# A change to a kernel

A Trainium2 kernel in raw Bass. Each change is traced through the code before it is run; then its result is given, and at the end why.

## The inputs

From the reference program:

~~~python
D_MODEL = 1024
BATCH = 1
SEQ = 128
DEPTH = 2
DEC_BATCH = 1
DEC_SEQ = 1024
PAST_LEN = 128
GRID_W = 64
N_RET_LAYERS = (DEPTH + 1) // 2
N_ATT_LAYERS = DEPTH // 2
HY_W = D_MODEL // 2
HY_EMB = 33
HY_BANDS = (HY_EMB - 1) // 2
HY_FF = 64
HY_TARGET = 1e-2
HY_FAST = 0.3
HY_SLOW = 1.5
RET_W = D_MODEL // 2
RET_HEADS = 4
RET_HEAD_DIM = RET_W // RET_HEADS
RET_CHUNK = 128
DIFF_HEADS = 8
DIFF_HEAD_DIM = D_MODEL // (2 * DIFF_HEADS)
Q_BLOCK = 128
ROPE_BASE = 10000.0
N_EXPERTS = 16
EC_FACTOR = 2
EXPERT_FF = 1024
EVEN_IN = 3 * HY_W + 4 * RET_W
EPS = 1e-6
kernel_name = "hyena_retnet_diffattn_ec_diffusion_step"
~~~

The reference program's inputs, by name, type and shape:

~~~text
x_prompt: float32 [1, 128, 1024]
x_sample: float32 [1, 1024, 1024]
state_ret: float32 [1, 1, 2, 4, 128, 128]
cache_k: float32 [1, 1, 128, 8, 128]
cache_v: float32 [1, 1, 128, 8, 128]
c: float32 [1, 1024]
c_ctx: float32 [1024]
w_mod: float32 [2, 1024, 6144]
b_mod: float32 [2, 6144]
norm1_g: float32 [2, 1024]
norm2_g: float32 [2, 1024]
w_in_even: float32 [1, 1024, 3584]
hy_short_w: float32 [1, 3, 1536]
hy_short_b: float32 [1, 1536]
hy_f1_w: float32 [1, 33, 64]
hy_f1_b: float32 [1, 64]
hy_freq1: float32 [1, 64]
hy_f2_w: float32 [1, 64, 64]
hy_f2_b: float32 [1, 64]
hy_freq2: float32 [1, 64]
hy_f3_w: float32 [1, 64, 2048]
hy_bias: float32 [1, 2, 512]
ret_decay: float32 [1, 2, 4]
w_out_even: float32 [1, 1024, 1024]
w_in_odd: float32 [1, 1024, 3072]
lam_q1: float32 [1, 64]
lam_k1: float32 [1, 64]
lam_q2: float32 [1, 64]
lam_k2: float32 [1, 64]
subln_g: float32 [1, 128]
w_out_odd: float32 [1, 1024, 1024]
moe_router: float32 [2, 1024, 16]
moe_wg: float32 [2, 16, 1024, 1024]
moe_wu: float32 [2, 16, 1024, 1024]
moe_wd: float32 [2, 16, 1024, 1024]
final_g: float32 [1024]
~~~

## The kernel

This version passes the check below. Parts that the changes do not touch are left out, as marked.

~~~python
from contextlib import ExitStack
import itertools
import math
import numpy as np
import concourse.bass as bass
from concourse import mybir
ALU = mybir.AluOpType
ACT = mybir.ActivationFunctionType
AX = mybir.AxisListType
F32 = mybir.dt.float32
I32 = mybir.dt.int32
U32 = mybir.dt.uint32
P = 128
D = 1024
DK = D // P
LAT, CTX = 1024, 128
NT = LAT + CTX
T = NT // P
# ... lines 19 to 21 left out
NE = 16
CAPL, CAPC = 2 * LAT // NE, 2 * CTX // NE
CAP = CAPL + CAPC
EPS = 1e-6
# ... lines 26 to 30 left out
def tables():
# ... lines 32 to 70 left out
    small = np.zeros((P, 16))
# ... lines 72 to 78 left out
    t["pick"] = i[:, None] % 32 == np.arange(NE)[None, :]
# ... lines 80 to 89 left out
def build(nc, a, out, tab):
    with ExitStack() as ctx:
        def sb(name, shape, dt=F32):
            return ctx.enter_context(nc.sbuf_tensor(name, shape, dt))
        made = {}
# ... lines 95 to 111 stand in the diff
                   "a.kt": ("r.kt", T), "a.s": ("r.stmm", 16), "a.t": ("r.sc", T), "a.pv": ("h.x", 8),
                   "a.ckT": ("r.ktev", T), "a.tev": ("r.oev", T), "a.e": ("h.vtev", 24), "h.xt": ("f.h3", 36), "h.cx": ("f.abs", 36), "h.cs": ("f.acc", 18), "f.f3w": ("f.ones", 1),
                   "h.Y": ("f.taps", 36), "h.uw": ("f.dftmm", 18), "h.yc": ("f.sum", 2), "h.xh": ("f.fold", 2),
                   "h.cxev": ("p.u", 12), "h.ycev": ("f.arg", 2), "h.yev": ("f.sin", 2), "h.u0b": ("f.hb", 16),
                   "a.cs": ("c.colT", 2), "a.cnm": ("c.cols", 2), "a.ce": ("c.scond", 1), "a.ca": ("mod.zero", 1),
                   "a.ct": ("mod.rows", 24), "a.ctev": ("mod.rowev", 24), "a.cv_mm": ("mod.cols", 24),
                   "a.con": ("mod.colev", 24), "a.cvar": ("f.h12", 2), "a.cstd": ("r.da", 7),
                   "a.nm": ("r.sm", T), "a.a": ("r.qf", 8), "a.oev": ("r.on", T), "a.var": ("r.var", 1)}
        def common(name):
            head, _, tail = name.partition(".")
# ... lines 122 to 128 stand in the diff
                made[name] = ctx.enter_context(nc.semaphore(name))
            return made[name]
        ahead = {"e.dn": 1, "e.to": 1, "e.rows": 1, "e.hid": 1, "e.scattered": 1}
        def at(name, value):
            base, off, name = common(name)
            return s(base), value + off + ahead.get(name, 0)
        ring = sb("ring", [P, NS, U])
        hT = sb("hT", [P, DK * NT])
        yT = sb("yT", [P, DK * NT])
        big = sb("big", [P, 2 * T * D])
        misc = sb("misc", [P, 2048])
        ident = sb("ident_sb", [P, P])
        colA = sb("colA", [P, P])
        colB = sb("colB", [P, 80])
        modc = sb("modc", [P, 2, 48, 2])
        amul = sb("amul", [P, 2, 2, 8, 2])
        scond = sb("scond", [P, 8, 2])
        tmp16 = sb("tmp16", [P, 8, 2])
        small = sb("small_sb", [P, 16])
        stat = sb("stat", [P, 3, T])
        cdft = sb("cdft", [P, 4, P])
        fcol = sb("fcol", [64, 4])
        dk = sb("dk", [P, 5, 8])
        kdec = sb("kdec", [P, 2, 4])
# ... lines 153 to 158 stand in the diff
        ps = ctx.enter_context(nc.psum_tensor("ps", [P, 8, 512], F32))
        def bank(b, n=1):
            return ps[:, b:b + n, :].rearrange("p b n -> p (b n)")
        xd = nc.dram_tensor("x_res", [LAT, D], F32, kind="Internal").ap()
        xcd = nc.dram_tensor("x_res_ctx", [CTX, D], F32, kind="Internal").ap()
        xn_d = nc.dram_tensor("x_normed", [LAT, D], F32, kind="Internal").ap()
# ... lines 165 to 167 left out
        aftd = nc.dram_tensor("aff_t", [NE, LAT], F32, kind="Internal").ap()
# ... lines 169 to 201 left out
        hTv = hT[:, :].rearrange("p (k t) -> p k t", k=DK)
        yTv = yT[:, :].rearrange("p (k t) -> p k t", k=DK)
        X = big[:, 0:T * D].rearrange("p (t d) -> p t d", t=T)
        XN = big[:, T * D:2 * T * D].rearrange("p (t d) -> p t d", t=T)
# ... lines 206 to 292 left out
        aff = yT[:, 0:144].rearrange("p (t e) -> p t e", t=T)
        affm = yT[:, 144:288].rearrange("p (t e) -> p t e", t=T)
        affT = yT[0:NE, 512:512 + NT]
# ... lines 296 to 302 left out
        iota = yT[:, 1920:2048]
        outT = yT[:, 3456:4480].rearrange("p (k c) -> p k c", k=8)
        onehot = yT[:, 4480:5504].rearrange("p (t n) -> p t n", t=8)
        ctxb = yT[:, 5504:7552].rearrange("p (e n) -> p e n", e=NE)
# ... lines 307 to 318 stand in the diff
            start_plan += [("sine", i, 0), ("mod", next(mods), 0)]
        for o in range(2):
            for j in range(2 * T):
# ... lines 322 to 324 left out
            start_plan.append(("sum", o, 0))
# ... lines 326 to 329 left out
        assert next(mods, None) is None
        even_jobs = ([(even_units[g], "N", t) for t in sum(at_first, ()) for g in range(2)]
                     + [(even_units[2], "T", c) for c in range(4)] + [(even_units[3], "T", c) for c in range(4)]
                     + [(even_units[4 + c // 4], "T", c % 4) for c in range(12)])
        odd_jobs = ([(odd_units[0], "N", t) for t in sum(by_three, ())]
# ... lines 335 to 362 left out
        def _(sp):
# ... lines 364 to 376 left out
            def experts(l):
                base = exp_units[l]
# ... lines 379 to 417 left out
        def _(pool):
            def ld(dst, src, name):
                pool.dma_start(dst, src).then_inc(s(name), 16)
# ... lines 421 to 473 left out
            def hyena():
# ... lines 475 to 495 left out
                for i in range(8):
                    if i < 7:
                        context(i + 1)
                    if 2 <= i < 6:
# ... lines 500 to 502 left out
                        ld(zT[1][:, i - 2, :], ud[8 + i - 2], "h.u2")
            hyena()
            def after_mixer(l):
# ... lines 506 to 511 stand in the diff
                            continue
                        pool.wait_ge(*at(f"o{l}.x", 2 * (t + 1)))
                        pool.dma_start(xd[t * P:(t + 1) * P, :], X[:, t, :]).then_inc(s(f"o{l}.x_out"), 16)
# ... lines 515 to 522 stand in the diff
                    for t in tiles:
                        if t == 8:
                            continue
                        pool.wait_ge(*at(f"n2{l}.xn", t + 1))
                        pool.dma_start(xn_d[t * P:(t + 1) * P, :], XN[:, t, :]).then_inc(s(f"o{l}.xn_out"), 16)
            def experts(l):
                m = f"e{l}."
                pool.wait_ge(*at(m + "affT", 2))
                pool.dma_start(aftd, affT[:, 0:LAT]).then_inc(s(m + "aft_out"), 16)
# ... lines 532 to 562 left out
            pool.wait_ge(*at("e0.xctx", 2))
            pool.dma_start(xcd, X[:, 8, :]).then_inc(s("x8.stored"), 16)
# ... lines 565 to 587 left out
            def norm_head(ch, h):
                pool.wait_ge(*at("a.var", h + 1))
# ... lines 590 to 614 left out
            for t in range(T):
                pool.wait_ge(*at("z.y", t + 1))
                dst = out[1][0, t * P:(t + 1) * P, :] if t < 8 else out[0][0]
                pool.dma_start(dst, XN[:, t, :]).then_inc(s("out"), 16)
# ... lines 619 to 621 left out
        def _(pe):
            pe.sem_inc(s("e.to"), ahead["e.to"])
            mm = nc.tensor.matmul
            tr = nc.tensor.transpose
            pe.wait_ge(*at("c.rows", 16 * 9))
            pe.wait_ge(*at("c.ident", 16))
            tr(ps[:, 0, 0:P], big[:, 0:P], ident[:, :]).then_inc(s("c.colT"), 1)
            tr(ps[:, 1, 0:73], big[0:73, P:2 * P], ident[0:73, 0:73]).then_inc(s("c.colT"), 1)
# ... lines 630 to 639 left out
            pe.wait_ge(*at("c.small", 32))
# ... lines 641 to 658 left out
            def sums(o):
# ... lines 660 to 662 left out
                i.then_inc(s("f.sum"), 1)
            for kind, o, j in start_plan:
# ... lines 665 to 681 left out
                elif kind == "dft":
# ... lines 683 to 694 left out
                    for half in range(2):
                        out_ = ps[:, b + half, :]
                        if j == 8:
                            i = mm(out_, cdft[:, half, :], FS[:, 8, half, :], start=True, stop=True)
                        elif j % 2 == 0:
                            for n in range(2):
                                i = mm(out_, fwd_even[f][:, 2 * half + n, kt * P:(kt + 1) * P],
                                       FS[:, 2 * half + n, f, :], start=n == 0, stop=n == 1)
                        else:
                            k = 2 * half + kt
                            for n in range(4):
                                i = mm(out_, fwd_odd[f][:, n, k * P:(k + 1) * P], FS[:, 4 + n, f, :],
# ... lines 707 to 725 stand in the diff
                if j >= 2:
                    pe.wait_ge(*at(p + "ev", j - 1))
                b = 3 * (j % 2)
                w = slot(n).rearrange("p (k n) -> p k n", k=DK)
                for k in range(DK):
                    if kind == "T":
                        for g in range(3):
                            i = mm(ps[:, b + g, 0:384], w[:, k, c * P:(c + 1) * P],
                                   hTv[:, k, g * 384:(g + 1) * 384], start=k == 0, stop=k == DK - 1)
                    else:
                        i = mm(ps[:, b, :], hTv[:, k, c * P:(c + 1) * P], w[:, k, :],
                               start=k == 0, stop=k == DK - 1)
                i.then_inc(s(p + "mm"), 1)
            def norm_project(p, groups, pj, jobs, per, behind={}):
                tiles = sum(groups, ())
                for j, t in enumerate(tiles):
                    pe.wait_ge(*at(p + "xn", j + 1))
                    if j >= 2:
                        pe.wait_ge(*at(p + "evA", j - 1))
                        pe.wait_ge(*at(p + "evD", j - 1))
                    for c in range(DK):
                        i = tr(ps[:, 4 + 2 * (j % 2) + c // 4, (c % 4) * P:(c % 4 + 1) * P],
                               XN[:, t, c * P:(c + 1) * P], ident[:, :])
                        if c % 4 == 3:
                            i.then_inc(s(p + ("tA", "tD")[c // 4]), 1)
                    if j:
                        pe.wait_ge(*at(p + "evA", j))
                        pe.wait_ge(*at(p + "evD", j))
                        for g in range(per):
                            job(pj, jobs, per * (j - 1) + g)
                pe.wait_ge(*at(p + "evA", T))
                pe.wait_ge(*at(p + "evD", T))
# ... lines 758 to 781 left out
            def forward(i):
# ... lines 783 to 800 left out
                ins.then_inc(s("h.cx"), 1)
# ... lines 802 to 865 left out
            def hyena():
                def back(i):
# ... lines 868 to 872 left out
                    mm(ps[:, 6, 0:P], specc[:, i % 2, 1, :], cdft[:, 3, :], start=False, stop=True).then_inc(s("h.yc"), 1)
# ... lines 874 to 907 left out
            def gate_part(l, j, b=7):
                g, half = j // 2, j % 2
                if b == 7 and j:
                    pe.wait_ge(*at(f"o{l}.gev", j))
                for c in range(4):
                    i = mm(ps[:, b, c * P:(c + 1) * P], modc[:, l, 16 + 4 * half + c, g:g + 1].to_broadcast([P, P]),
                           ident[:, :], start=True, stop=True)
                i.then_inc(s(f"o{l}.g"), 1)
            def out_part(l, j, ks, first, last):
                n = (oute_units, outo_units)[l][j % 2]
                landed(pe, n)
                w = slot(n).rearrange("p (k n) -> p k n", k=DK)
                for k in ks:
                    i = mm(ps[:, j % 4, :], yTv[:, k, (j // 2) * P:(j // 2 + 1) * P], w[:, k, :],
# ... lines 922 to 948 stand in the diff
                           pick.rearrange("p (o e) -> p o e", o=1).to_broadcast([P, 8, NE]), start=True, stop=True)
                i.then_inc(s(m + "lg"), 1)
                pe.wait_ge(*at(m + "aff", 1))
                for t in range(T):
                    i = tr(ps[0:NE, 1 + t // 4, (t % 4) * P:(t % 4 + 1) * P], aff[:, t, :], ident[:, :])
                    if t in (3, 7, 8):
                        i.then_inc(s(m + "at"), 1)
                def all_rows(e):
                    return ident[0:NE, e:e + 1].to_broadcast([NE, P])
                pe.wait_ge(*at(m + "affT", 2))
                for h in range(2):
                    i = mm(ps[:, 5 + h, :], all_rows(0), affT[:, 512 * h:512 * h + 512], start=True, stop=True)
                i.then_inc(s(m + "cast"), 1)
                pe.wait_ge(*at(m + "affT", 3))
                for e in range(NE):
                    i = mm(ps[:, e // 4, (e % 4) * P:(e % 4 + 1) * P], all_rows(e), affT[:, LAT:NT],
                           start=True, stop=True)
                    if e % 4 == 3:
                        i.then_inc(s(m + "cb"), 1)
# ... lines 968 to 976 left out
                def context_in(g, ks, bk):
                    e0, n = ctx_groups[g]
# ... lines 979 to 982 left out
                    i.then_inc(s(m + "cx"), 1)
# ... lines 984 to 997 left out
                for e in range(NE):
# ... lines 999 to 1002 left out
                    for f in range(8):
# ... lines 1004 to 1020 left out
                        if f == 7 and not more:
# ... lines 1022 to 1025 left out
                            i.then_inc(s(m + "c0"), 1)
# ... lines 1027 to 1070 left out
                for half in range(2):
                    pe.wait_ge(*at(m + "c1ev", half + 1))
                    hs = slice(512 * half, 512 * half + 512)
                    mm(ps[:, 3 + half, :], gcT[:, 0, :], octr[:, 0, hs], start=True, stop=False)
                    mm(ps[:, 3 + half, :], gcT[:, 1, :], octr[:, 1, hs], start=False, stop=True).then_inc(s(m + "cm"), 1)
                pe.wait_ge(*at(m + "rows", NE))
# ... lines 1077 to 1113 left out
            def attention():
# ... lines 1115 to 1117 left out
                def scores(n, m):
# ... lines 1119 to 1129 left out
                    mm(ps[:, 3 * m + 2, 0:P], own, ckT[near, h, :],
                       start=True, stop=True, tile_position=(64 * m, 0)).then_inc(s("a.s"), 1)
                def turn(src, before, nt, first=True, ninth=True, oev=None):
# ... lines 1133 to 1140 left out
                    if ninth and nt == 9:
                        pe.wait_ge(*at("a.tev", before + 1))
                        tr(ps[:, 6, 0:P], src(8), ident[:, :]).then_inc(s("a.t"), 1)
# ... lines 1144 to 1180 left out
                for j in (2, 3):
                    pe.wait_ge(*at("o1.gev", j - 1))
# ... lines 1183 to 1185 left out
                pe.wait_ge(*at("a.tev", head_tev[-1]))
            pe.wait_ge(*at("f.spec", 18))
            pe.wait_ge(*at("mod.colev", len(mod_units)))
            norm_project("n10.", at_first, "p.", even_jobs, 2)
# ... lines 1190 to 1203 stand in the diff
            act.sem_inc(s("e.dn"), ahead["e.dn"])
            A = nc.scalar.activation
            def give_back(n):
                act.sem_inc(s(f"slot{n % NS}_free"), 1)
# ... lines 1208 to 1210 left out
            for kind, o, j in start_plan:
# ... lines 1212 to 1219 left out
                elif kind == "mod":
# ... lines 1221 to 1224 left out
                    A(mrow[o % 2], ps[:, 6, :], ACT.Copy).then_inc(s("mod.rowev"), 1)
            def norm(p, l, n, x_ready, groups=by_three, rows=None):
                def columns(js):
                    for j in js:
                        t = groups[j // 3][j % 3]
                        act.wait_ge(*at(p + "tA", j + 1))
                        g = int(t == 8)
                        for c in range(4):
                            i = A(hTv[:, c, t * P:(t + 1) * P], ps[:, 2 * (j % 4) if rows is None else 4 + 2 * (j % 2), c * P:(c + 1) * P],
                                  ACT.Identity, scale=amul[:, l, n, c, g:g + 1], bias=modc[:, l, 24 * n + c, g:g + 1])
                        i.then_inc(s(p + "evA"), 1)
                if rows is not None:
                    for k, tiles in enumerate(groups):
                        for t in tiles:
                            act.wait_ge(*x_ready(t))
                            A(XN[:, t, :], X[:, t, :], ACT.Square, accum_out=stat[:, 0, t:t + 1]).then_inc(s(p + "ssq"), 1)
                        act.wait_ge(*at(p + "var", k + 1))
                        A(stat[:, 2, tiles[0]:tiles[0] + 3], stat[:, 1, tiles[0]:tiles[0] + 3], ACT.Sqrt
                          ).then_inc(s(p + "std"), 1)
                        if k == 0:
                            columns(range(2))
                    for j in range(2, T):
                        rows(j - 2)
                        columns((j,))
                    rows(T - 2)
                    rows(T - 1)
                    return
                for k, tiles in enumerate(groups):
# ... lines 1253 to 1265 stand in the diff
                act.wait_ge(*at("r.d", 2))
                A(dk[:, 3, :], dk[:, 1, :], ACT.Ln).then_inc(s("r.da"), 1)
                act.wait_ge(*at("r.d", 3))
                A(cdec[:, :], dk[:, 0, :], ACT.Exp, scale=float(P)).then_inc(s("r.da"), 1)
# ... lines 1270 to 1313 left out
            def turned(i):
                for u, n in enumerate((512, 512, P)):
                    act.wait_ge(*at("h.vt", 3 * i + u + 1))
                    if u == 0 and i >= 6:
                        act.wait_ge(*at("h.x", i - 3))
                        act.wait_ge(*at("h.cx", i - 3))
                    A(vt[i][:, 512 * u:512 * u + n], ps[:, 6 + u % 2, 0:n], ACT.Copy).then_inc(s("h.vtev"), 1)
# ... lines 1321 to 1329 left out
            def context(i):
                act.wait_ge(*at("h.cx", i + 1))
                if i >= 2:
                    act.wait_ge(*at("h.cs", i - 1))
                A(xcev[:, i % 2], ps[:, 7, 0:2 * P].rearrange("p (f c) -> p f c", f=2), ACT.Copy).then_inc(s("h.cxev"), 1)
            def retention():
                for t in range(T):
                    act.wait_ge(*at("r.kt", t + 1))
                    A(ktok[:, t, :], ps[:, 6 + t % 2, :], ACT.Copy).then_inc(s("r.ktev"), 1)
                for c in range(T):
                    act.wait_ge(*at("r.o", c + 1))
                    act.wait_ge(*at("r.vd", min(9 + c + 1, 16)))
                    A(vtok[:, c, :], ps[:, 4 + c % 2, :], ACT.Copy).then_inc(s("r.oev"), 1)
                act.wait_ge(*at("r.var", 1))
                A(gstf[:, 108:144], gstf[:, 108:144], ACT.Sqrt).then_inc(s("r.std"), 1)
                turned(0)
                context(0)
                for t in range(T):
                    act.wait_ge(*at("r.ot", t + 1))
                    A(yTv[:, 4:8, t * P:(t + 1) * P], ps[:, 6 + t % 2, :].rearrange("p (h n) -> p h n", h=RH),
                      ACT.Copy).then_inc(s("r.otev"), 1)
            def hyena():
                def convolved(i):
# ... lines 1353 to 1355 left out
                    A(dst[:, LAT:NT], ps[:, 6, 0:P], ACT.Copy).then_inc(s("h.ycev"), 1)
                    act.wait_ge(*at("h.y", i + 1))
                    A(dst[:, 0:LAT].rearrange("p (m r) -> p r m", r=4),
                      ps[:, 4:6, :].rearrange("p b (r m) -> p (b r) m", r=2), ACT.Copy).then_inc(s("h.yev"), 1)
# ... lines 1360 to 1370 left out
            def gate_rows(l):
                for g in range(2):
                    for half in range(2):
                        act.wait_ge(*at(f"o{l}.g", 2 * g + half + 1))
                        A(grow[:, g, half * 512:(half + 1) * 512], ps[:, 4 + half if l else 7, :], ACT.Copy
                          ).then_inc(s(f"o{l}.gev"), 1)
# ... lines 1377 to 1385 stand in the diff
                    act.wait_ge(*at(m + "at", g + 1))
                    w = 512 if g < 2 else P
                    A(affT[:, 512 * g:512 * g + w], ps[0:NE, 1 + g, 0:w], ACT.Copy).then_inc(s(m + "affT"), 1)
                for g in range(4):
                    act.wait_ge(*at(m + "cb", g + 1))
                    A(ctxb[:, 4 * g:4 * g + 4, :], ps[:, g, :].rearrange("p (e n) -> p e n", e=4), ACT.Copy
                      ).then_inc(s(m + "cbev"), 1)
                def found_out(e):
                    act.wait_ge(*at(m + "fr", e + 1))
                    A(found_rows, ps[:, 7, 0:P], ACT.Copy).then_inc(s(m + "frev"), 1)
                def context_in(g, ks, bk, n_done):
                    e0, n = ctx_groups[g]
                    w = n * CAPC
                    act.wait_ge(*at(m + "cx", n_done + 1))
                    for j, k in enumerate(ks):
                        i = A(xc[:, e0:e0 + n, k, :], ps[:, bk, j * w:(j + 1) * w].rearrange("p (e c) -> p e c", e=n),
# ... lines 1402 to 1405 left out
                for e in range(NE):
# ... lines 1407 to 1420 left out
                    if e == NE - 1:
                        act.wait_ge(*at(m + "c0", 1))
                        A(gcT, ps[:, 7, 0:2 * P].rearrange("p (g n) -> p g n", g=2), ACT.Copy).then_inc(s(m + "c0ev"), 1)
                        for h in range(2):
                            A(octr[:, 0, 512 * h:512 * h + 512], ps[:, h, :], ACT.Copy).then_inc(s(m + "c0ev"), 1)
                    act.wait_ge(*at(m + "to", e))
                    for d in range(8):
# ... lines 1428 to 1430 left out
                        A(outT[:, d, :], ps[:, 3 + d % 2, 0:CAPL], ACT.Copy,
                          scale=modc[:, l, 40 + d, 0:1])
                        A(oc[:, d, CAPC * e:CAPC * e + CAPC], ps[:, 3 + d % 2, CAPL:CAP], ACT.Copy,
                          scale=modc[:, l, 40 + d, 1:2]).then_inc(s(m + "dn"), 1)
                for h in range(2):
                    act.wait_ge(*at(m + "c1", h + 1))
                    A(octr[:, 1, 512 * h:512 * h + 512], ps[:, h, :], ACT.Copy).then_inc(s(m + "c1ev"), 1)
            def context_exps():
                landed(act, ctx_unit)
                act.wait_ge(*at("a.cnm", 2))
                for m in range(2):
                    for h in range(AH):
                        i = A(cxe[:, m, h, :], ps[:, 1 + 3 * m + h // 4, (h % 4) * P:(h % 4 + 1) * P], ACT.Exp,
                              bias=cxnm[:, m, h:h + 1], accum_out=cxsum[:, m, h:h + 1])
# ... lines 1445 to 1450 left out
            def kept_keys():
                act.wait_ge(*at("a.kt", 1))
                for g in range(2):
                    A(kcrow[:, g * 512:(g + 1) * 512], ps[:, 6 + g, :], ACT.Copy).then_inc(s("a.kctx"), 1)
# ... lines 1455 to 1460 left out
            def context_root():
                act.wait_ge(*at("a.cvar", 1))
                A(cxstd, cxvar, ACT.Sqrt).then_inc(s("a.cstd"), 1)
            def context_out():
                act.wait_ge(*at("a.ct", 2))
                for g in range(2):
                    A(yTv[:, 4 * g:4 * g + 4, LAT:NT], ps[:, 6 + g, :].rearrange("p (h n) -> p h n", h=4), ACT.Copy,
                      scale=lamc[:, 6:7]).then_inc(s("a.ctev"), 1)
            def attention():
                def exps(n):
# ... lines 1471 to 1474 left out
                    for m in range(2):
                        act.wait_ge(*at("a.nm", 2 * n + m + 1))
                        c = (n % 4) * 8
                        A(eb[:, n % 2, m, 0:w], bank(3 * m, 3)[:, 0:w], ACT.Exp,
                          bias=gstf[:, c + 2 + m:c + 3 + m], accum_out=gstf[:, c + 4 + m:c + 5 + m]
                          ).then_inc(s("a.e"), 1)
                def evacuate(dst, before, nt, **kw):
                    for g in range((nt + 3) // 4):
                        w = min(512, nt * P - 512 * g)
                        act.wait_ge(*at("a.t", before + g + 1))
                        A(dst(512 * g, w), ps[:, 6 + g % 2, 0:w], ACT.Copy, **kw).then_inc(s("a.tev"), 1)
# ... lines 1486 to 1488 left out
                for n, (h, q) in enumerate(steps):
# ... lines 1490 to 1495 left out
                    if q == head_step and h:
                        evacuate(lambda o, w: yTv[:, h - 1, o:o + w], done, 8, scale=lamc[:, 6:7])
                        done = head_tev[h - 1]
                gate_rows(1)
                evacuate(lambda o, w: yTv[:, AH - 1, o:o + w], done, 8, scale=lamc[:, 6:7])
            act.wait_ge(*at("f.dftmm", 18))
            norm("n10.", 0, 0, lambda t: at(f"x{t}.landed", 16), at_first, even_rows)
            decays()
            for j in range(18, len(even_jobs)):
# ... lines 1505 to 1511 stand in the diff
            behind = {26: (context_exps,), 27: (kept_keys,), 28: (context_turned,), 30: (cached_keys, context_root),
                      31: (context_out,)}
            for j in range(T, len(odd_jobs)):
                odd_job(j)
# ... lines 1516 to 1522 stand in the diff
        def _(dve):
            ts, tt, stt = nc.vector.tensor_scalar, nc.vector.tensor_tensor, nc.vector.scalar_tensor_tensor
            cp, rec, ms = nc.vector.tensor_copy, nc.vector.reciprocal, nc.vector.memset
# ... lines 1526 to 1544 left out
            def sine_layer(i):
# ... lines 1546 to 1553 left out
                ts(harg, harg, 3.1415925, -3.1415925, ALU.min, ALU.max).then_inc(s("f.arg"), 1)
# ... lines 1555 to 1572 left out
            for kind, o, j in start_plan:
# ... lines 1574 to 1588 left out
                elif kind == "sum":
                    add_taps(o, 8)
                    first_taps(8)
                    dve.wait_ge(*at("f.sum", o + 1))
                    ch(ts(facc, ps[:, 4:6, :], EPS, None, ALU.add))
                    rec(facc, facc).then_inc(s("f.fold"), 1)
# ... lines 1595 to 1634 left out
            def rstd(p, k, tiles):
                sl = slice(tiles[0], tiles[0] + 3)
                dve.wait_ge(*at(p + "ssq", 3 * (k + 1)))
                ts(stat[:, 1, sl], stat[:, 0, sl], 1.0 / D, EPS, ALU.mult, ALU.add).then_inc(s(p + "var"), 1)
                dve.wait_ge(*at(p + "std", k + 1))
                ch(rec(stat[:, 1, sl], stat[:, 2, sl]))
            def normed(p, k, tiles):
                rstd(p, k, tiles)
                for t in tiles:
                    ts(XN[:, t, :], X[:, t, :], stat[:, 1, t:t + 1], None, ALU.mult).then_inc(s(p + "xn"), 1)
            def norm(p, l, n, groups=by_three, begin=0, early=False):
                def columns(js):
                    for j in js:
                        t = groups[j // 3][j % 3]
                        dve.wait_ge(*at(p + "tD", j + 1))
                        g = int(t == 8)
                        for c in range(4, 8):
                            i = ts(hTv[:, c, t * P:(t + 1) * P],
                                   ps[:, 5 + 2 * (j % 2) if early else 2 * (j % 4) + 1, (c - 4) * P:(c - 3) * P],
                                   amul[:, l, n, c, g:g + 1], modc[:, l, 24 * n + c, g:g + 1], ALU.mult, ALU.add)
                        i.then_inc(s(p + "evD"), 1)
                if early:
                    normed(p, 0, groups[0])
                    columns(range(2))
                    normed(p, 1, groups[1])
                    normed(p, 2, groups[2])
                    columns(range(2, T))
                    return
                for k in range(begin, 2):
                    normed(p, k, groups[k])
                columns(range(3))
                normed(p, 2, groups[2])
                columns(range(3, T))
            heads = lambda x: x.rearrange("p (h n) -> p h n", h=RH)
            def decays():
                dve.wait_ge(*at("r.tab", 16 * 6))
                dve.wait_ge(*at("c.small", 32))
# ... lines 1672 to 1677 left out
                ts(dk[:, 4, :], dk[:, 1, :], -1.0, None, ALU.add).then_inc(s("r.d"), 1)
# ... lines 1679 to 1686 left out
                for d in range(2):
                    ts(kdec[:, d, :], dk[:, 0, 4 * d:4 * d + 4], small[:, d:d + 1], None, ALU.mult)
                    for h in range(RH):
                        lg = dk[:, 0, 4 * d + h:4 * d + h + 1]
# ... lines 1691 to 1716 left out
            def retention():
# ... lines 1718 to 1780 left out
                ts(gstf[:, 108:144], gmv[:, :, 1], EPS, None, ALU.add).then_inc(s("r.var"), 1)
                dve.wait_ge(*at("r.std", 1))
# ... lines 1783 to 1790 left out
            def hyena():
# ... lines 1792 to 1829 left out
                def sums(i):
                    y2, g = yb[i % 2].rearrange("p (g e f c) -> p g e f c", g=2, e=2, f=2), spec[i % 3]
                    dve.wait_ge(*at("h.cx", min(i + 2, 8)))
# ... lines 1833 to 1844 left out
                for i in range(8):
                    item(i)
                    sums(i)
                    if i >= 2:
# ... lines 1849 to 1854 stand in the diff
                for t in range(T):
                    g = int(t == 8)
                    dve.wait_ge(*at(f"x{t}.landed", 16 * (2 + 2 * l if t < 8 else 2 + l)))
                    for half in range(2):
                        hs = slice(512 * half, 512 * half + 512)
# ... lines 1860 to 1871 stand in the diff
                wide = lambda x: x.rearrange("p (t o) -> p t o", o=1).to_broadcast([P, T, NE])
                ch(nc.vector.tensor_reduce(rowmax[:, 0, :], lg, AX.X, ALU.max))
                tt(affm, lg, wide(rowmax[:, 0, :]), ALU.subtract).then_inc(s(m + "sub"), 1)
                dve.wait_ge(*at(m + "exp", 1))
                ch(nc.vector.tensor_reduce(rowmax[:, 1, :], affm, AX.X, ALU.add))
                ch(rec(rowmax[:, 1, :], rowmax[:, 1, :]))
                tt(aff, affm, wide(rowmax[:, 1, :]), ALU.mult).then_inc(s(m + "aff"), 1)
                dve.wait_ge(*at(m + "aff", 1))
                for b in range(2):
                    cp(tg[:, b, :, 0], small[:, 2:10])
                ch(ms(cnt, 0.0))
                def column(b, e):
                    ch(cp(tg[:, b, :, 1:2], aff[:, 0:8, e:e + 1]))
                def rank_tile(row, b, t):
                    mine = tg[:, b, t, 1:2]
                    t0 = P * t
                    if t0:
                        ch.raised(ts(junk[:, 0:t0], row[:, 0:t0], mine, 0.0, ALU.is_ge, ALU.add,
                                     accum_out=cnt[:, t, 0:1]))
                    ch.raised(ts(junk[:, t0:LAT], row[:, t0:LAT], mine, 0.0, ALU.is_gt, ALU.add,
                                 accum_out=cnt[:, t, 1:2]))
                    ch(stt(eqjunk, row[:, t0:t0 + P], mine, lower, ALU.is_equal, ALU.mult,
                           accum_out=cnt[:, t, 2:3]))
                def finish_rank(n):
                    nc.vector.tensor_reduce(rank, cnt, AX.X, ALU.add).then_inc(s(m + "ranked"), 1)
# ... lines 1897 to 1905 left out
                def context_ranks(g):
                    e0, n = ctx_groups[g]
# ... lines 1908 to 1923 left out
                def columns_in(e):
# ... lines 1925 to 1928 left out
                    for bk in range(2):
                        dve.wait_ge(*at(m + "ti", 2 * e + bk + 1))
# ... lines 1931 to 1934 left out
                dve.wait_ge(*at(m + "cast", 1))
# ... lines 1936 to 1946 left out
                for e in range(NE):
# ... lines 1948 to 1971 left out
                    ts(orow[e % 2], bank(5, 2), gate[:, e % 2, 0:1], None, ALU.mult).then_inc(s(m + "rows"), 1)
                for half in range(2):
                    hs = slice(512 * half, 512 * half + 512)
                    dve.wait_ge(*at(m + "cm", half + 1))
                    tt(X[:, 8, hs], X[:, 8, hs], ps[:, 3 + half, :], ALU.add).then_inc(s(m + "xctx"), 1)
# ... lines 1977 to 1989 left out
            def context_attention():
                landed(dve, ctx_unit)
                dve.wait_ge(*at("a.cs", 1))
                for m in range(2):
                    nc.vector.tensor_reduce(cxnm[:, m, :], ps[:, 1 + 3 * m:3 + 3 * m, :].rearrange("p b (h k) -> p (b h) k", h=4),
                                            AX.X, ALU.max, negate=True).then_inc(s("a.cnm"), 1)
# ... lines 1996 to 2011 left out
                ts(cxvar, cxssq, 1.0 / P, EPS, ALU.mult, ALU.add).then_inc(s("a.cvar"), 1)
# ... lines 2013 to 2016 left out
            def attention():
# ... lines 2018 to 2025 left out
                def mix(n):
# ... lines 2027 to 2032 left out
                    e0, e1 = eb[:, n % 2, 0, 0:w], eb[:, n % 2, 1, 0:w]
                    stt(e0, e1, gstf[:, c + 7:c + 8], e0, ALU.mult, ALU.add).then_inc(s("a.a"), 1)
# ... lines 2035 to 2037 left out
                for n, (h, q) in enumerate(steps):
# ... lines 2039 to 2049 left out
                    ts(o[:, q, :], ps[:, 7, 0:P], gstf[:, r:r + 1], None, ALU.mult).then_inc(s("a.oev"), 1)
                    dve.wait_ge(*at("a.oev", n + 1))
                    ch(stt(junk2, o[:, q, :], 1.0, o[:, q, :], ALU.mult, ALU.mult, accum_out=gstf[:, 36 + q:37 + q]))
                    if q == 7:
                        if h:
                            dve.wait_ge(*at("a.on", h))
                        ch(ts(gstf[:, 48:56], gstf[:, 36:44], 1.0 / P, EPS, ALU.mult, ALU.add))
                        ts(gstf[:, 60:68].bitcast(I32), gstf[:, 48:56].bitcast(I32), 1, None, ALU.arith_shift_right
                           ).then_inc(s("a.var"), 1)
                        dve.wait_ge(*at("a.var", h + 1))
                dve.wait_ge(*at("a.on", AH))
            norm("n10.", 0, 0, at_first, early=True)
            decays()
            short_conv()
            retention()
            hyena()
# ... lines 2066 to 2079 stand in the diff
                rstd("z.", k, tiles)
                for t in tiles:
                    stt(XN[:, t, :], X[:, t, :], stat[:, 1, t:t + 1], misc[:, 0:1024], ALU.mult, ALU.mult
                        ).then_inc(s("z.y"), 1)
_OUTS = [(1, CTX, D), (1, LAT, D), (1, 1, 2, RH, P, P), (1, 1, CTX, AH, P), (1, 1, CTX, AH, P)]
def kernel(**inputs):
# ... lines 2086 to 2088 left out
    arrays, a, tab = {}, {}, {}
# ... lines 2090 to 2092 left out
    for name, v in tables().items():
        arrays["tab_" + name] = v
        tab[name] = nc.dram_tensor("tab_" + name, v.shape, F32, kind="ExternalInput").ap()
# ... lines 2096 to 2099 left out
~~~

## The check

Each version is built for the chip and then run in the instruction-level simulator with its race detector on. The run must end, and the outputs must be finite and agree with the reference within bounds. A version can fail by a data race, a semaphore race, a deadlock, NaN or inf, wrong values, a read of memory that it has not written, or a refusal by the build. The simulator fills memory that was never written with NaN and refuses most reads of bytes that still belong to an earlier tile. The race detector takes semaphore waits and drains, with what follows from them, as order. Queue order serves between TensorE's matmuls and transposes, except in the row-tile case below; on another engine it does not order a compute instruction's write after an earlier compute instruction's read, whatever the distance. It also counts as data races, when nothing orders them, two engines on one PSUM bank and 32-partition quadrant, reads included; two matmuls from different row tiles of one tiling mode into one bank and quadrant; and two Pool instructions in which different Q7 cores both read or both write the same 16 partitions, the cores being counted from each operand's start partition. A wait on an engine's compute instruction covers its earlier compute instructions. Most reads of SBUF or PSUM bytes last written under another tensor's name are refused, padding included.

## Change 1, to the kernel above

~~~diff
--- before.py
+++ after.py
@@ -95,17 +95,17 @@
         shared = {"n10.": ("n.", 0), "n20.": ("n.", 1), "n11.": ("n.", 2), "n21.": ("n.", 3), "z.": ("n.", 4),
                   "o0.": ("o.", 0), "o1.": ("o.", 1), "e0.": ("e.", 0), "e1.": ("e.", 1),
                   "m0.": ("m.", 0), "m1.": ("m.", 1)}
-        adds = {"n.ssq": T, "n.var": 3, "n.std": 3, "n.xn": T, "n.tA": T, "n.tD": T, "n.evA": T, "n.evD": T,
+        adds = {"n.ssq": T, "n.var": (0, 3, 7, 10, 14), "n.std": (0, 3, 7, 10, 14), "n.xn": T, "n.tA": T, "n.tD": T, "n.evA": T, "n.evD": T,
                 "n.y": 0, "n.g": 0,
                 "o.g": 4, "o.gev": 4, "o.mm": 2 * T, "o.x": 2 * T, "o.x_out": 16 * 8, "o.xn_out": 16 * 8,
                 "m.big_free": 1,
-                "e.tab": 64, "e.lg": 4, "e.lpart": 3, "e.sub": 1, "e.exp": 1, "e.aff": 1, "e.at": 3, "e.affT": 3,
+                "e.tab": 48, "c.small": 16, "e.lg": 4, "e.lpart": 3, "e.sub": 1, "e.exp": 1, "e.aff": 1, "e.at": 3, "e.affT": 3,
                 "e.aft_out": 16, "e.bc0": 7 * 16, "e.bc1": 8 * 16, "e.oh": NE, "e.ranked": NE, "e.ix": NE,
                 "e.pe_ctx": 15, "e.act_ctx": 14, "e.dve_ctx": 4,
                 "e.fr": NE, "e.frev": NE, "e.idx": NE, "e.xs0": 8 * 16, "e.xs1": 8 * 16, "e.ti": 2 * NE, "e.te": 2 * NE,
                 "e.gu": 8 * NE, "e.sg": 8 * NE, "e.hid": 8 * NE, "e.d": 8 * NE, "e.dn": 8 * NE,
                 "e.to": NE, "e.rows": NE, "e.added": 16 * NE, "e.scattered": NE}
-        carried = {"e.cast": ("e.pe_ctx", 0), "e.cb": ("e.pe_ctx", 1), "e.cx": ("e.pe_ctx", 5), "e.c0": ("e.pe_ctx", 10),
+        carried = {"e.rw": ("c.small", 32), "e.cast": ("e.pe_ctx", 0), "e.cb": ("e.pe_ctx", 1), "e.cx": ("e.pe_ctx", 5), "e.c0": ("e.pe_ctx", 10),
                    "e.c1": ("e.pe_ctx", 11), "e.cm": ("e.pe_ctx", 13),
                    "e.cbev": ("e.act_ctx", 0), "e.cxev": ("e.act_ctx", 4), "e.c0ev": ("e.act_ctx", 9),
                    "e.c1ev": ("e.act_ctx", 12), "e.coh": ("e.dve_ctx", 0), "e.xctx": ("e.dve_ctx", 2),
@@ -122,7 +122,8 @@
             pre, k = shared.get(head + ".", (head + ".", 0))
             name = pre + tail if _ else name
             base, off = carried.get(name, (name, 0))
-            return base, off + (k * adds[base] if k else 0), name
+            each = adds[base] if k else 0
+            return base, off + (each[k] if isinstance(each, tuple) else k * each), name
         def s(name):
             name = common(name)[0]
             if name not in made:
@@ -153,6 +154,7 @@
         cdec = sb("cdec", [P, 8])
         gst = sb("gst", [P, 3, T * 8])
         lamc = sb("lamc", [P, 8])
+        rw = cdft[:, 0, :]
         gstf = gst[:, :, :].rearrange("p a t -> p (a t)")
         ones = gstf[:, 0:P]
         gmv = gstf[:, 0:72].rearrange("p (j c) -> p j c", c=2)
@@ -307,12 +309,14 @@
         junk = yT[:, 7552:8576]
         eqjunk = yT[:, 8576:8704]
         found_rows = yT[:, 8704:8832]
-        rw = yT[:, 2048:2176]
         pick = yT[:, 2176:2192]
         lpart = yT[:, 2304:2304 + NT]
         ctx_groups = ((0, 4), (4, 12))
         by_three = ((0, 1, 2), (3, 4, 5), (6, 7, 8))
         at_first = ((6, 7, 8), (0, 1, 2), (3, 4, 5))
+        second_norm_groups = ((0, 1, 2), (3, 4, 5), (6, 7), (8,))
+        turn_behind = {8: 0, 9: 1, 10: 2, 14: 3, 15: 4, 16: 5}
+        turn_bank = (4, 4, 4, 4, 4, 4, 2, 4, 0)
         mods = iter(range(len(mod_units)))
         start_plan = []
         for i in range(2):
@@ -506,6 +510,10 @@
                 if l == 0:
                     pool.wait_ge(*at("m0.big_free", 1))
                     load_x(a["x_sample"][0], a["x_prompt"][0])
+                if l:
+                    pool.wait_ge(*at("e0.lg", 4))
+                ld(rw.rearrange("p (k e) -> p k e", k=DK),
+                   a["moe_router"][l].rearrange("(k p) e -> p k e", p=P), f"e{l}.rw")
                 for tiles in by_three:
                     for t in tiles:
                         if t == 8:
@@ -515,8 +523,6 @@
                     if tiles[0] == 6:
                         pool.wait_ge(*at(f"o{l}.mm", 18))
                         m = f"e{l}."
-                        ld(rw.rearrange("p (k e) -> p k e", k=DK),
-                           a["moe_router"][l].rearrange("(k p) e -> p k e", p=P), m + "tab")
                         ld(pick, tab["pick"], m + "tab")
                         ld(lower, tab["lower"], m + "tab")
                         ld(iota, tab["iota"], m + "tab")
@@ -707,19 +713,26 @@
                                        start=n == 0, stop=n == 3)
                     i.then_inc(s("f.dftmm"), 1)
             mod_cols(len(mod_units) - 1)
-            def norm(p, groups=by_three):
-                for j, t in enumerate(sum(groups, ())):
-                    pe.wait_ge(*at(p + "xn", j + 1))
-                    if j >= 4:
-                        pe.wait_ge(*at(p + "evA", j - 3))
-                        pe.wait_ge(*at(p + "evD", j - 3))
-                    for c in range(DK):
-                        i = tr(ps[:, 2 * (j % 4) + c // 4, (c % 4) * P:(c % 4 + 1) * P],
-                               XN[:, t, c * P:(c + 1) * P], ident[:, :])
-                        if c % 4 == 3:
-                            i.then_inc(s(p + ("tA", "tD")[c // 4]), 1)
-                pe.wait_ge(*at(p + "evA", T))
-                pe.wait_ge(*at(p + "evD", T))
+            def turn_tile(p, j):
+                pe.wait_ge(*at(p + "xn", j + 1))
+                if j:
+                    pe.wait_ge(*at(p + "evA", j if j < 6 else 6))
+                    pe.wait_ge(*at(p + "evD", j if j < 6 else 6))
+                for c in range(DK):
+                    i = tr(ps[:, turn_bank[j] + c // 4, (c % 4) * P:(c % 4 + 1) * P],
+                           XN[:, j, c * P:(c + 1) * P], ident[:, :])
+                    if c % 4 == 3:
+                        i.then_inc(s(p + ("tA", "tD")[c // 4]), 1)
+            def logits(l, j, bk):
+                p, m = f"n2{l}.", f"e{l}."
+                pe.wait_ge(*at(m + "rw", 16))
+                pe.wait_ge(*at(p + "evA", 3 * j + 3))
+                pe.wait_ge(*at(p + "evD", 3 * j + 3))
+                for k in range(DK):
+                    g, wide = k % 4, 32 if k < 4 else NE
+                    i = mm(ps[32 * g:32 * g + wide, bk, 0:384], rw[:, NE * k:NE * k + wide],
+                           hTv[:, k, 384 * j:384 * (j + 1)], start=k < 4, stop=k >= 4, tile_position=(0, 32 * g))
+                i.then_inc(s(m + "lg"), 1)
             def job(p, jobs, j):
                 n, kind, c = jobs[j]
                 landed(pe, n)
@@ -922,27 +935,35 @@
                            start=first and k == ks[0], stop=last and k == ks[-1])
                 if last:
                     i.then_inc(s(f"o{l}.mm"), 1)
+            def second_norm_behind(l, j):
+                if j == 8:
+                    pe.wait_ge(*at(f"o{l}.gev", 4))
+                if j in turn_behind:
+                    turn_tile(f"n2{l}.", turn_behind[j])
+                if j == 11:
+                    logits(l, 0, 6)
             def out_project(l, us):
                 p = f"o{l}."
                 for j in range(2 * T):
                     if j >= 4:
                         pe.wait_ge(*at(p + "x", j - 3))
                     out_part(l, j, range(DK) if j >= 4 else (range(4), (AH - 1,))[l], j >= 4, True)
+                    second_norm_behind(l, j)
+                pe.wait_ge(*at(p + "x", 2 * T - 2))
+                turn_tile(f"n2{l}.", 6)
+                turn_tile(f"n2{l}.", 7)
+                logits(l, 1, 7)
                 pe.wait_ge(*at(p + "mm", 2 * T))
                 for n in us:
                     pe.sem_inc(s(f"slot{n % NS}_free"), 1)
                 pe.wait_ge(*at(p + "x", 2 * T))
-                pe.wait_ge(*at(p + "gev", 4))
+                turn_tile(f"n2{l}.", 8)
+                pe.wait_ge(*at(f"e{l}.lpart", 1))
+                logits(l, 2, 6)
             def experts(l):
                 m = f"e{l}."
                 base = exp_units[l]
-                pe.wait_ge(*at(m + "tab", 64))
-                for j in range(3):
-                    for k in range(DK):
-                        g, wide = k % 4, 32 if k < 4 else NE
-                        i = mm(ps[32 * g:32 * g + wide, j, 0:384], rw[:, NE * k:NE * k + wide],
-                               hTv[:, k, 384 * j:384 * (j + 1)], start=k < 4, stop=k >= 4, tile_position=(0, 32 * g))
-                    i.then_inc(s(m + "lg"), 1)
+                pe.wait_ge(*at(m + "tab", 48))
                 pe.wait_ge(*at(m + "lpart", 3))
                 for t in range(T):
                     i = mm(ps[:, 3 + t // 4, (t % 4) * P:(t % 4 + 1) * P], lpart[:, t * P:(t + 1) * P],
@@ -1190,14 +1211,12 @@
             retention()
             hyena()
             out_project(0, oute_units)
-            norm("n20.")
             experts(0)
             norm_project("n11.", by_three, "q.", odd_jobs, 1,
                          {26: context_scores, 27: context_keys, 28: context_turn, 29: context_values, 30: cached_keys,
                           31: context_out})
             attention()
             out_project(1, outo_units)
-            norm("n21.")
             experts(1)
         @block.scalar
         def _(act):
@@ -1253,13 +1272,54 @@
                     for t in tiles:
                         act.wait_ge(*x_ready(t))
                         A(XN[:, t, :], X[:, t, :], ACT.Square, accum_out=stat[:, 0, t:t + 1]).then_inc(s(p + "ssq"), 1)
-                    if k == 2 and l is not None:
-                        columns(range(3))
                     act.wait_ge(*at(p + "var", k + 1))
                     A(stat[:, 2, tiles[0]:tiles[0] + 3], stat[:, 1, tiles[0]:tiles[0] + 3], ACT.Sqrt
                       ).then_inc(s(p + "std"), 1)
-                if l is not None:
-                    columns(range(3, T))
+            def second_norm(l):
+                p, m = f"n2{l}.", f"e{l}."
+                def square(t):
+                    act.wait_ge(*at(f"o{l}.x", 2 * t + 2))
+                    A(XN[:, t, :], X[:, t, :], ACT.Square, accum_out=stat[:, 0, t:t + 1]).then_inc(s(p + "ssq"), 1)
+                def root(k):
+                    sl = slice(second_norm_groups[k][0], second_norm_groups[k][-1] + 1)
+                    act.wait_ge(*at(p + "var", k + 1))
+                    A(stat[:, 2, sl], stat[:, 1, sl], ACT.Sqrt).then_inc(s(p + "std"), 1)
+                def columns(t):
+                    act.wait_ge(*at(p + "tA", t + 1))
+                    g = int(t == 8)
+                    for c in range(4):
+                        i = A(hTv[:, c, t * P:(t + 1) * P], ps[:, turn_bank[t], c * P:(c + 1) * P],
+                              ACT.Identity, scale=amul[:, l, 1, c, g:g + 1], bias=modc[:, l, 24 + c, g:g + 1])
+                    i.then_inc(s(p + "evA"), 1)
+                def parts(j):
+                    act.wait_ge(*at(f"o{l}.mm", 2 * T))
+                    act.wait_ge(*at(m + "lg", j + 1))
+                    A(lpart[:, 384 * j:384 * (j + 1)], ps[:, (6, 7, 6)[j], 0:384], ACT.Copy).then_inc(s(m + "lpart"), 1)
+                square(0)
+                square(1)
+                square(2)
+                root(0)
+                square(3)
+                columns(0)
+                square(4)
+                columns(1)
+                columns(2)
+                square(5)
+                root(1)
+                square(6)
+                columns(3)
+                square(7)
+                columns(4)
+                root(2)
+                columns(5)
+                columns(6)
+                square(8)
+                columns(7)
+                root(3)
+                parts(0)
+                parts(1)
+                columns(8)
+                parts(2)
             def decays():
                 act.wait_ge(*at("r.d", 1))
                 A(dk[:, 2, :], dk[:, 1, :], ACT.Exp, scale=-1.0).then_inc(s("r.da"), 1)
@@ -1377,9 +1437,6 @@
             def experts(l):
                 m = f"e{l}."
                 base = exp_units[l]
-                for j in range(3):
-                    act.wait_ge(*at(m + "lg", j + 1))
-                    A(lpart[:, 384 * j:384 * (j + 1)], ps[:, j, 0:384], ACT.Copy).then_inc(s(m + "lpart"), 1)
                 act.wait_ge(*at(m + "sub", 1))
                 A(affm, affm, ACT.Exp).then_inc(s(m + "exp"), 1)
                 for g in range(3):
@@ -1505,7 +1562,7 @@
                 even_job(j)
             retention()
             hyena()
-            norm("n20.", 0, 1, lambda t: at("o0.x", 2 * t + 2))
+            second_norm(0)
             experts(0)
             norm("n11.", 1, 0, lambda t: at(f"x{t}.landed", 48) if t < 8 else at("e0.xctx", 2),
                  rows=odd_job)
@@ -1516,7 +1573,7 @@
                 for part in behind.get(j, ()):
                     part()
             attention()
-            norm("n21.", 1, 1, lambda t: at("o1.x", 2 * t + 2))
+            second_norm(1)
             experts(1)
             norm("z.", None, 0, lambda t: at(f"x{t}.landed", 80) if t < 8 else at("e1.xctx", 2))
         @block.vector
@@ -1849,6 +1906,23 @@
                         gated(i - 2)
                 gated(6)
                 gated(7)
+            def second_normed(l, k):
+                p, tiles = f"n2{l}.", second_norm_groups[k]
+                sl = slice(tiles[0], tiles[-1] + 1)
+                dve.wait_ge(*at(p + "ssq", tiles[-1] + 1))
+                ts(stat[:, 1, sl], stat[:, 0, sl], 1.0 / D, EPS, ALU.mult, ALU.add).then_inc(s(p + "var"), 1)
+                dve.wait_ge(*at(p + "std", k + 1))
+                ch(rec(stat[:, 1, sl], stat[:, 2, sl]))
+                for t in tiles:
+                    ts(XN[:, t, :], X[:, t, :], stat[:, 1, t:t + 1], None, ALU.mult).then_inc(s(p + "xn"), 1)
+            def second_columns(l, t):
+                p = f"n2{l}."
+                dve.wait_ge(*at(p + "tD", t + 1))
+                g = int(t == 8)
+                for c in range(4, 8):
+                    i = ts(hTv[:, c, t * P:(t + 1) * P], ps[:, turn_bank[t] + 1, (c - 4) * P:(c - 3) * P],
+                           amul[:, l, 1, c, g:g + 1], modc[:, l, 24 + c, g:g + 1], ALU.mult, ALU.add)
+                i.then_inc(s(p + "evD"), 1)
             def out_project(l):
                 p = f"o{l}."
                 dve.wait_ge(*at(p + "gev", 4))
@@ -1860,12 +1934,22 @@
                         dve.wait_ge(*at(p + "mm", 2 * t + half + 1))
                         ch(tt(XN[:, t, hs], ps[:, (2 * t + half) % 4, :], grow[:, g, hs], ALU.mult))
                         tt(X[:, t, hs], X[:, t, hs], XN[:, t, hs], ALU.add).then_inc(s(p + "x"), 1)
-                    if t in (3, 6):
-                        normed(f"n2{l}.", t // 3 - 1, by_three[t // 3 - 1])
+                        j = 2 * t + half
+                        if j in (7, 13):
+                            second_normed(l, j // 7 - 1)
+                        if j == 16:
+                            second_normed(l, 2)
+                        if j in turn_behind:
+                            second_columns(l, turn_behind[j])
+                second_columns(l, 6)
+                second_normed(l, 3)
+                second_columns(l, 7)
+                second_columns(l, 8)
             def experts(l):
                 m = f"e{l}."
-                dve.wait_ge(*at(m + "tab", 64))
+                dve.wait_ge(*at(m + "tab", 48))
                 dve.wait_ge(*at(f"n2{l}.evD", T))
+                dve.wait_ge(*at(m + "lpart", 2))
                 ms(ps[:, 7, 0:P], 0.0)
                 dve.wait_ge(*at(m + "lg", 4))
                 lg = bank(3, 3).rearrange("p (t e) -> p t e", e=P)[:, 0:T, 0:NE]
@@ -2066,14 +2150,12 @@
             dve.wait_ge(*at("h.z", 8))
             dve.sem_inc(s("m0.big_free"), 1)
             out_project(0)
-            norm("n20.", 0, 1, begin=2)
             experts(0)
             norm("n11.", 1, 0, early=True)
             rope()
             context_attention()
             attention()
             out_project(1)
-            norm("n21.", 1, 1, begin=2)
             experts(1)
             dve.wait_ge(*at("z.g", 16))
             for k, tiles in enumerate(by_three):
~~~

### Trace

1. The diff in order.
 - `adds`: `n.var` and `n.std` become tuples (0, 3, 7, 10, 14), `e.tab` drops 64 to 48, and `c.small` 16 is new. `carried`: `e.rw` rides on `c.small` at 32.
 - `common` indexes the tuples.
 - `rw` moves from yT to `cdft[:, 0, :]`.
 - New tables: `second_norm_groups`, `turn_behind`, `turn_bank`.
 - Pool: the router load moves to the head of `after_mixer`.
 - PE: `turn_tile` and `logits` run inside `out_project` (banks 4/5, 2/3, 0/1 for turns, 6/7/6 for logits).
 - ACT: `second_norm` interleaves squares, roots, columns and parts.
 - DVE: `second_normed` and `second_columns` run inside `out_project`; `experts` waits `lpart` 2 before the memset of bank 7.

2. Do the offsets agree? Groups per norm are 3 (n10), 4 (n20), 3 (n11), 4 (n21), 3 (z). The sums before each are 0, 3, 7, 10, 14, as in the tuple. The planned increments fit.

3. Can `c.small` be met wrongly? Table loads bring it to 32, the first router load to 48, the second to 64. `e0.rw` 16 gives 48; `e1.rw` 16 gives 32+16+16 = 64. The first router load follows `m0.big_free`, which DVE gives after `decays` waited for 32. The second follows `e0.lg` 4, which PE reaches after its `e0.rw` wait. These waits are separated.

4. Is `cdft[:, 0, :]` free? Its visible readers are PE matmuls of the filter and context transforms. Pool's load follows `m0.big_free`, behind DVE's `h.z` 8. At l=1 the Pool wait on `e0.lg` 4 comes after all router reads of layer 0. The printed readers are covered. Lines left out could hold others.

5. `e.tab`: pick, lower and iota give 3 * 16 = 48, and both waits ask 48. It closes.

6. PE banks. `out_part` uses j % 4. Tiles 0 to 5 turn in banks 4/5, each behind `evA` j and `evD` j. Tile 6 uses banks 2/3, last held by j=14 and 15; `pe.wait_ge(*at(p + "x", 2 * T - 2))` is x 16 and covers them. Tile 7 reuses 4/5 behind ev 6. Tile 8 uses 0/1 behind x 18. Logits 0 takes bank 6, logits 1 bank 7, and logits 2 takes bank 6 again after `lpart` 1. The gates are read out by `gev` 4 at j=8. No bank overlap appears.

7. `lpart` lies in yT, which `out_part` reads. ACT's `parts` waits for `o.mm` 18, so the last yT read is complete. That is the needed wait.

8. DVE loop by hand. First relevant trip, j=7: `if j in (7, 13): second_normed(l, j // 7 - 1)` gives 7 // 7 - 1 = 0. Group (0,1,2): wait ssq 3, var 1, wait std 1, xn 1 to 3. Then j=8, 9, 10 run `second_columns` for tiles 0, 1, 2, waiting tD 1, 2, 3.

9. Middle trip, j=13: 13 // 7 is 1, so the argument is 1 - 1 = 0, not 1. Does another call handle group 1? At j=16 the call passes 2, and after the loop it passes 3. Group (3,4,5) is never normalized; group 0 is done twice.

10. What does the second call do? It waits ssq 3 (already met), writes `stat[:, 1, 0:3]` with var 2, waits std 1 (already met), takes the reciprocal of `stat[:, 2, 0:3]`, and rewrites `XN[:, 0:3, :]` with increments xn 4, 5, 6. ACT's `root(1)` sees var 2 and takes the root of `stat[:, 1, 3:6]`, stale values of an earlier norm. Counts still total 9 for xn and 4 for var, so nothing starves there.

11. Is the rewrite of XN tiles 0 to 2 ordered with their readers? PE: DVE waited tD 1 to 3 at j=8 to 10, so the second-half turns of those tiles are complete. Pool: after `at(f"n2{l}.xn", t + 1)` it issues `pool.dma_start(xn_d[t * P:(t + 1) * P, :], XN[:, t, :]).then_inc(s(f"o{l}.xn_out"), 16)`. That DMA reads XN tile 0 once xn 1 is seen. Between j=7 and j=13 DVE waits only for `o.mm`, `x{t}.landed`, tD, std and its own chain. None follows from the completion of `xn_out`. The Trainium skill's DMA page says that only the full completion count orders a transfer with later accesses. The DMA read and the DVE write at j=13 are therefore unordered.

12. A second place: xn 6 now lets Pool store `XN[:, 5, :]`. ACT's `square(5)` writes the same bytes, with x 12 as its condition and `columns(2)` before it. DVE at j=13 waits for ssq 3, and its latest link to ACT, `o.mm` 14 behind the evA 3 wait of PE's `logits(l, 0, 6)`, reaches no further than `columns(2)`, ahead of `square(5)`. So the store of tile 5 and `square(5)` are unordered too. The correct group would have waited ssq 6.

13. Values: PE turns `XN[:, 3:6, :]` holding squares from ACT rather than normalized rows. hT columns of tiles 3 to 5, and `xn_d` rows 384 to 767, are wrong. That is finite but far off, and would fail at the comparison.

14. Does the order of waits hang before this? At j=13 DVE waits only on things already given. PE at j=14 waits xn 4, given by the duplicate call, and evA 3. ACT reaches `columns(3)` after `root(1)` on var 2 and `square(6)` on x 14. At j=16, `second_normed(l, 2)` needs ssq 8, thus x 16, and ACT passes `square(7)` after `columns(3)`, whose tA 4 comes at PE's j=14. No cycle appears.

15. Weighing: 13 // 7 - 1 = 0 is certain on every schedule. It leaves tiles 3 to 5 unnormalized and rewrites tiles 0 to 2 beneath Pool's stores without a wait. The race is met inside layer 0's output projection, ahead of any output comparison. The forecast is a data race, with wrong values behind it.

Verdict before the run: it fails with a data race (chance of passing: 3 in 100).

### Result

The version failed with a data race.

~~~text
RaceCondition: Single-core race (core 0)
WRITE(stat) without proper synchronization with prior op WRITE(stat) which is DVE instruction #822, but this WRITE is only synchronized with DVE instructions through #820.
Prior Instruction I-21154 : DVE TensorScalarPtr wait:S[n.ssq]>=12 out=[dt.float32@stat_set+9:[[27, 128], [1, 3]]] in=[dt.float32@stat_set:[[27, 128], [1, 3]], 0.0009765625, 0.000001] op0=AluOpType.mult reverse0=False op1=AluOpType.add reverse1=False apply_transpose=False is_tensor_scalar_addr=False is_scalar_tensor_tensor=False is_tensor_tensor_scan=False negate_second_output=False  update:S[n.var]++1
Current Instruction I-21156 : DVE Reciprocal wait:S[n.std]>=4 out=[dt.float32@stat_set+9:[[27, 128], [1, 3]]] in=[dt.float32@stat_set+18:[[27, 128], [1, 3]]]  update:S[dve.chain]++1
~~~

## Trying a fix

Step 9 found this fault. The second call with argument 0 issues #822, waiting for `n.ssq` 12 (9 + 3), and the reciprocal waits for `n.std` 4 (3 + 1), already given, so both write `stat_set+9` unordered. The repair must make j=13 select group 1.

~~~diff
--- before.py
+++ after.py
@@ -1937,5 +1937,5 @@
                         j = 2 * t + half
                         if j in (7, 13):
-                            second_normed(l, j // 7 - 1)
+                            second_normed(l, j // 6 - 1)
                         if j == 16:
                             second_normed(l, 2)
~~~

7 // 6 - 1 is 0 and 13 // 6 - 1 is 1, so the second call waits for `ssq` 6 and `std` 2, and ACT's `root(1)` gives the latter only after `var` 2. The counts stay 9 and 4, and the order of waits closes in every engine. The remaining risk is a fault hidden behind this one: a PSUM bank taken at j=8 or j=11, or a left-out reader of `cdft`. Passing is more likely than not. Chance of passing: 77 in 100.

The patched version passed the check.

The pass confirms that selecting group 1 at j=13 removes the reported race and leaves no fault that the check sees; the patched version was not run on a chip. The patch cures the fault and gives up no overlap and no part of the change, since groups 0 and 1 keep their places at j=7 and j=13. The bank and `cdft` risks of the forecast did not show. The printed code shows no other place to mend.

## Why change 1 failed

Each group needs its own call, because `root(k)` is what orders the two DVE writes of `stat[:, 1, sl]`: it waits for the `ts` increment of `n.var` and then raises `n.std`, for which `rec` waits. A repeated index finds that handshake already spent. Before the change `if t in (3, 6)` with `t // 3 - 1` gave 0 and 1, and `begin=2` left the third group to `norm`.

A chip would be harmed too: by the code, group (3, 4, 5) is never normalized, whatever the timing. Those wrong values are not run. The Trainium skill's VectorE page denies that DRAIN makes a same-engine read-after-write safe; the reported pair is a write after a write, and it was not run on a chip.

The trace in hindsight. Step 9 decided it. The reported pair was missed: step 10 saw std 1 already met but did not ask what then orders `rec` after `ts`; steps 11 and 12 put the race on XN instead.

Step 11 is false in "DVE waits only for `o.mm`, `x{t}.landed`, tD, std and its own chain": `second_normed` also waits for ssq 3. That wait covers no store, so the unordered XN pair stands by the code, not run.

The patched version has neither the rewrite of tiles 0 to 2 nor the race of step 12, since its group 1 waits for ssq 6, behind `square(5)`. The cause of the wrong values of step 13 is gone too. Step 4 rested partly on left-out lines.

To carry over. When a loop position is turned into a group index by arithmetic, compute it for every listed position. For a repeated index, ask which cross-engine waits are already met, and whether one of them was the only order between two writes of one engine to the same bytes.
